# A change to a kernel

A Trainium2 kernel in Tile. Each change is traced through the code before it is run; then its result is given, and at the end why.

## The inputs

From the reference program:

~~~python
D_MODEL = 1024
BATCH = 1
SEQ = 256
DEPTH = 2
HEAD_DIM = 64
N_Q_HEADS = 8
N_KV_HEADS = 2
MIX_WIDTH = N_Q_HEADS * HEAD_DIM
KV_WIDTH = N_KV_HEADS * HEAD_DIM
N_MIXERS = 3
D_FF = 4 * D_MODEL
ROPE_THETA = 10000.0
EPS = 1e-6
NEG_INF = -1e30
Q_BLOCK = 128
IDX_HEADS = 4
IDX_DIM = 64
DSA_TOPK_MAX = 256
SWA_WINDOW = 128
CMP_LEN = 32
CMP_STRIDE = 16
CMP_HIDDEN = 256
SLC_LEN = 64
SLC_TOPN = 16
SLC_Q_BLOCK = 64
NSA_WINDOW = 512
FORCE_SCORE = 1e9
IN_SIZES = (
    MIX_WIDTH, KV_WIDTH, KV_WIDTH, IDX_HEADS * IDX_DIM, IDX_DIM, IDX_HEADS,
    MIX_WIDTH, KV_WIDTH, KV_WIDTH,
    MIX_WIDTH, KV_WIDTH, KV_WIDTH, KV_WIDTH, KV_WIDTH, KV_WIDTH, KV_WIDTH, 3 * N_Q_HEADS,
    N_MIXERS * D_MODEL,
)
D_IN = sum(IN_SIZES)
IN_OFFSETS = tuple(int(o) for o in np.cumsum(IN_SIZES)[:-1])
kernel_name = "hybrid_dsa_swa_nsa_block"
_drawn_inputs = setup_inputs
def setup_inputs(seed: int = 0) -> dict:
    key = jax.random.key(seed)
    ks = jax.random.split(key, 18)
    def nrm(k, shape, scale):
        return jax.random.normal(k, shape, jnp.float32) * scale
    return {
        "x": nrm(ks[0], (BATCH, SEQ, D_MODEL), 1.0),
        "norm_mix": 1.0 + nrm(ks[1], (DEPTH, D_MODEL), 0.1),
        "w_in": nrm(ks[2], (DEPTH, D_MODEL, D_IN), D_MODEL ** -0.5),
        "q_norm": 1.0 + nrm(ks[3], (DEPTH, N_MIXERS, HEAD_DIM), 0.1),
        "k_norm": 1.0 + nrm(ks[4], (DEPTH, N_MIXERS, HEAD_DIM), 0.1),
        "sinks": nrm(ks[5], (DEPTH, N_Q_HEADS), 1.0),
        "cmp_pe_k": nrm(ks[6], (DEPTH, CMP_LEN, HEAD_DIM), 0.1),
        "cmp_pe_v": nrm(ks[7], (DEPTH, CMP_LEN, HEAD_DIM), 0.1),
        "w_ck1": nrm(ks[8], (DEPTH, CMP_LEN * HEAD_DIM, CMP_HIDDEN), (CMP_LEN * HEAD_DIM) ** -0.5),
        "w_ck2": nrm(ks[9], (DEPTH, CMP_HIDDEN, HEAD_DIM), (CMP_HIDDEN / 2) ** -0.5),
        "w_cv1": nrm(ks[10], (DEPTH, CMP_LEN * HEAD_DIM, CMP_HIDDEN), (CMP_LEN * HEAD_DIM) ** -0.5),
        "w_cv2": nrm(ks[11], (DEPTH, CMP_HIDDEN, HEAD_DIM), (CMP_HIDDEN / 2) ** -0.5),
        "w_branch": nrm(ks[12], (DEPTH, N_MIXERS, MIX_WIDTH, D_MODEL), MIX_WIDTH ** -0.5),
        "w_out": nrm(ks[13], (DEPTH, D_MODEL, D_MODEL), D_MODEL ** -0.5),
        "norm_mlp": 1.0 + nrm(ks[14], (DEPTH, D_MODEL), 0.1),
        "w_up": nrm(ks[15], (DEPTH, D_MODEL, D_FF), D_MODEL ** -0.5),
        "w_down": nrm(ks[16], (DEPTH, D_FF, D_MODEL), D_FF ** -0.5),
    }
def setup_inputs(seed=0):
    import zlib
    import numpy as np
    out = dict(_drawn_inputs(seed))
    spreads = {}
    factors = {'sinks': 4.487, 'cmp_pe_k': 6.368, 'q_norm': 2.691}
    for name, (base, spread) in spreads.items():
        noise = np.random.default_rng([zlib.crc32(name.encode()), seed]).standard_normal(out[name].shape)
        drawn = base * np.exp(spread * noise) if base else spread * noise
        out[name] = __import__('jax').numpy.asarray(drawn.astype(out[name].dtype))
    for name, factor in factors.items():
        out[name] = (out[name] * factor).astype(out[name].dtype)
    return out
~~~

## The kernel

This version passes the check below. Parts that the changes do not touch are left out, as marked.

~~~python
from contextlib import ExitStack
import numpy as np
import concourse.bass as bass
import concourse.tile as tile
from concourse import mybir
from concourse._compat import with_exitstack
F32 = mybir.dt.float32
F32R = mybir.dt.float32r
BF16 = mybir.dt.bfloat16
AF = mybir.ActivationFunctionType
ALU = mybir.AluOpType
AX = mybir.AxisListType
PSUM = bass.MemoryType.PSUM
P = 128
T = 256
NT = 2
D = 1024
KC = D // P
HD = 64
DFF = 4096
DEPTH = 2
# ... lines 22 to 27 stand in the diff
O_QC, O_KC, O_VC, O_KS, O_VS, O_KW, O_VW = 1860, 2372, 2500, 2628, 2756, 2884, 3012
O_GC, O_GM = 3140, 3164
C_ID = 0
C_M1 = C_ID + P
C_SW = C_M1 + T
# ... lines 33 to 68 left out
def trunk(ctx: ExitStack, tc: tile.TileContext, A: dict, out: bass.AP):
# ... lines 70 to 75 left out
    lay = mk("lay")
# ... lines 77 to 80 left out
    gmp, pp, ptp, otp = mk("gmp", 3), mk("pp", 2), mk("ptp", 2), mk("otp", 2)
    st, sm = mk("st", 2), mk("sm", 3)
    ps_lin = mk("ps_lin", 4, PSUM)
    ps_s = mk("ps_s", 2, PSUM)
    ps_t = mk("ps_t", 1, PSUM)
    ps_o = mk("ps_o", 1, PSUM)
    uid = [0]
    def til(pool_, shape, dt, tag):
        uid[0] += 1
        return pool_.tile(shape, dt, tag=tag, name=f"{tag}_{uid[0]}")
    def bank(pool_, tag, dt=F32):
        return til(pool_, [P, 512], dt, tag)
    ident = cp.tile([P, P], F32, name="ident")
    act.dma_start(out=ident, in_=A["consts"][:, C_ID:C_ID + P])
    xs = []
    for t in range(NT):
        x_t = cp.tile([P, D], F32, name=f"x{t}")
        xs.append(x_t)
# ... lines 99 to 123 stand in the diff
    dve.tensor_copy(cols, rows_ps[:, :96])
    gcol = cols[:, 0:32].rearrange("p (i l k) -> p i l k", i=2, l=DEPTH)
    pe_t = cols[:, 32:96].rearrange("p (i l a) -> p i l a", i=2, l=DEPTH)
    windows = [cp.tile([P, 8, 66], F32R, name=f"windows{i}") for i in range(2)]
    for w in windows:
        pool.memset(w.bitcast(F32), 0.0)
    nhalf = cp.tile([P, 8], F32, name="nhalf")
    pool.memset(nhalf, -0.5)
# ... lines 132 to 138 left out
    mk_later, mk_sw = masks[:, P:T], masks[:, T:2 * T]
# ... lines 140 to 149 left out
    def wload(src, kk, n):
        raw = til(wraw, [P, 1024], F32, "raw")
# ... lines 152 to 154 left out
    def wsplit(raw2d):
        n = raw2d.shape[-1]
        wh = til(wsp, [P, 512], F32R, "wh")
        wl = til(wsp, [P, 512], F32R, "wl")
        act.copy(wh[:, :n], raw2d)
        dve.tensor_tensor(out=wl[:, :n], in0=raw2d, in1=wh[:, :n].bitcast(F32), op=ALU.subtract)
        return wh[:, :n], wl[:, :n]
    def mm3(ps, ah, al, bh, bl, first, last):
        pe.matmul(ps, lhsT=ah, rhs=bh, start=first, stop=False)
        pe.matmul(ps, lhsT=ah, rhs=bl, start=False, stop=False)
        pe.matmul(ps, lhsT=al, rhs=bh, start=False, stop=last)
    def linear(ps, xh, xl, w, c0, n):
        kc = w.shape[0] // P
# ... lines 168 to 179 stand in the diff
    def transposed_half(src, t, hf, hi, lo, gain=None):
        ps = bank(ps_s, "s")
        for c in range(4):
            k = hf * 4 + c
            pe.transpose(ps[:, c * P:(c + 1) * P], src[:, k * P:(k + 1) * P], ident)
        tk = slice(t * P, (t + 1) * P)
        if gain is None:
            split_psum(hi[:, hf * 4:hf * 4 + 4, tk], lo[:, hf * 4:hf * 4 + 4, tk], ps.rearrange("p (c q) -> p c q", c=4))
# ... lines 188 to 196 left out
    def x_pair():
        return til(lay, [P, KC, T], F32R, "xTh"), til(lay, [P, KC, T], F32R, "xTl")
    def sum_sq(t):
        junk = til(t4p, [P, D], BF16, "t4")
        ss = til(sm, [P, 1], F32, f"ss{t}")
        act.activation(junk, xs[t], AF.Square, accum_out=ss)
        return ss
    xh, xl = x_pair()
    for hf in range(2):
        for t in range(NT):
# ... lines 207 to 222 stand in the diff
            pool.tensor_copy(gs[:, :, 0:32], g[:, l, :, 32:64])
            pool.tensor_copy(gs[:, :, 32:64], g[:, l, :, 0:32])
            for kind, base, gg in (("c", cb, g[:, l]), ("s", sb, gs)):
                tb = til(lay, [P, 3, NT, HD], F32, f"tab{key}{kind}")
                pool.tensor_tensor(
                    out=tb,
                    in0=base[:, None].to_broadcast([P, 3, NT, HD]),
                    in1=gg[:, :, None, :].to_broadcast([P, 3, NT, HD]),
                    op=ALU.mult,
                )
                tabs[key + kind] = tb
        def inv_rms(z, h):
            sq = til(mp, [P, 512], F32, "m")[:, :h * HD]
            act.activation(sq, z, AF.Square)
            ss = til(sm, [P, 8], F32, "qss")[:, :h]
# ... lines 238 to 256 left out
        def q_stack(y, h, dst, t):
            hl = til(hlp, [P, 8, P], F32R, "qhl")
            y3 = y.rearrange("p (h d) -> p h d", h=h)
            act.copy(hl[:, :h, 0:HD], y3)
            dve.tensor_tensor(out=hl[:, :h, HD:P], in0=y3, in1=hl[:, :h, 0:HD].bitcast(F32), op=ALU.subtract)
            for b in range(h // 4):
                ps = bank(ps_t, "t", F32R)
                for i in range(4):
                    pe.transpose(ps[:, i * P:(i + 1) * P], hl[:, b * 4 + i, :], identr)
                act.copy(
                    dst[:, b * 4:b * 4 + 4, t * P:(t + 1) * P],
                    ps.bitcast(F32).rearrange("p (h q) -> p h q", h=4),
                )
        def k_stack(y, h, dst, t):
            hl = til(khp, [P, 2, 192], F32R, "khl")
            y3 = y.rearrange("p (h d) -> p h d", h=h)
            act.copy(hl[:, :h, 0:HD], y3)
            dve.tensor_tensor(out=hl[:, :h, HD:P], in0=y3, in1=hl[:, :h, 0:HD].bitcast(F32), op=ALU.subtract)
            act.copy(hl[:, :h, P:192], hl[:, :h, 0:HD].bitcast(F32))
            ps = bank(ps_t, "t", F32R)
            for i in range(2):
                for g in range(h):
                    pe.transpose(ps[:, (i * h + g) * P:(i * h + g + 1) * P], hl[:, g, i * HD:i * HD + P], identr)
            act.copy(
                dst[:, :, :, t * P:(t + 1) * P],
                ps[:, :2 * h * P].bitcast(F32).rearrange("p (i h q) -> p i h q", i=2, h=h),
            )
        iqT = til(vtp, [P, 4, T], F32R, "iqT")
        ikT = til(vtp, [P, 2, 1, T], F32R, "ikT")
        iw = []
# ... lines 287 to 292 stand in the diff
                w = til(lay, [P, 4], F32, f"iw{t}")
# ... lines 294 to 302 stand in the diff
            m.qT = til(qtp, [P, 8, T], F32R, "qT")
# ... lines 304 to 317 stand in the diff
            act.activation(z.rearrange("p (n d) -> p n d", n=n), src, AF.Copy, scale=rstd[t])
            ss = inv_rms(z, h)
            r = til(sm, [P, 8], F32, "rk")[:, :h]
            pool.tensor_tensor(out=r, in0=ss, in1=nhalf[:, :h], op=ALU.pow)
            y = rope(z, h, tabs["kc"][:, i, t], tabs["ks"][:, i, t])
            y3 = y.rearrange("p (h d) -> p h d", h=h)
            dve.tensor_tensor(out=y3, in0=y3, in1=r[:, :, None].to_broadcast([P, h, HD]), op=ALU.mult)
            return y
        def values(ps, c0, t, dst):
            v = ps[:, c0:c0 + P].rearrange("p (g d) -> p g d", g=2)
            for i in range(2):
                act.activation(dst[:, t, :, i, :], v, AF.Copy, scale=rstd[t])
        def new_v(tag):
            return til(vtp, [P, NT, 2, 2, HD], F32, f"vS{tag}")
        def keys_values(m, c0, i, tag):
            m.kT = til(vtp, [P, 2, 2, T], F32R, f"kT{tag}")
# ... lines 334 to 343 stand in the diff
                w = (t + 1) * P
                per = 512 // w
                sc = til(lay, [P, T], F32, f"score{t}")[:, :w]
                for b in range(4 // per):
                    ps = bank(ps_s, "s")
                    p3 = ps.rearrange("p (h k) -> p h k", h=per)
                    for i in range(per):
                        for j in range(2):
                            pe.matmul(p3[:, i, :], lhsT=iqT[:, b * per + i, t * P:(t + 1) * P], rhs=ikT[:, j, 0, :w], start=j == 0, stop=j == 1)
                    rel = til(t4p, [P, per, w], F32, "t4")
                    act.activation(rel, p3, AF.Relu)
                    for i in range(per):
                        h = b * per + i
                        dve.scalar_tensor_tensor(
# ... lines 358 to 370 stand in the diff
        def scores(ps3, heads, q, t, rhs, mask):
            n, w = ps3.shape[1], ps3.shape[2]
            mw = mask.shape[-1]
            per = n // len(heads)
            for i, h in enumerate(heads):
                for j in range(2):
                    pe.matmul(ps3[:, i * per:(i + 1) * per, :], lhsT=q[:, h, t * P:(t + 1) * P], rhs=rhs(j, h // 4), start=(i == 0 and j == 0), stop=False)
            pe.matmul(ps3[:, :, w - mw:], lhsT=neg_i, rhs=mask[:, None, :].to_broadcast([P, n, mw]), start=False, stop=True)
        def softmax_rows(ps3, rq, sinks=None, gate=None):
# ... lines 380 to 388 left out
            pr = til(pp, [P, 512], F32, "pr")
            p3 = pr.rearrange("p (r k) -> p r k", r=n)
# ... lines 391 to 405 left out
        def turned(pr):
            ps = bank(ps_t, "t")
            for i in range(4):
                pe.transpose(ps[:, i * P:(i + 1) * P], pr[:, i * P:(i + 1) * P], ident)
            pt = til(ptp, [P, 512], F32, "pt")
            act.copy(pt, ps)
            return pt
        def rq_of(m, t, heads):
            return [m.rq[t][:, h:h + 1] for h in heads]
        def new_o():
            return til(otp, [P, 4, T], F32R, "oTh"), til(otp, [P, 4, T], F32R, "oTl")
        def finish_o(po, g, t, o):
            p4 = po.rearrange("p (c a q) -> p c a q", c=2, a=2)
            for a in range(2):
                rr = slice(a * 64, (a + 1) * 64)
                hi = o[0][rr, 2 * g:2 * g + 2, t * P:(t + 1) * P]
                act.copy(hi, p4[rr, :, a, :])
                dve.tensor_tensor(out=o[1][rr, 2 * g:2 * g + 2, t * P:(t + 1) * P], in0=p4[rr, :, a, :], in1=hi.bitcast(F32), op=ALU.subtract)
        def lhs_v(v, kt, g):
            return v[:, kt, g].rearrange("p i d -> p (i d)")
        def attend(m, mask, sinks=False):
            m.o = new_o()
            for t in range(NT):
                w = (t + 1) * P
                nh = 4 // (t + 1)
                for g in range(2):
                    po = None
                    for b in range(4 // nh):
                        h0 = 4 * g + b * nh
                        heads = list(range(h0, h0 + nh))
                        ps = bank(ps_s, "s")
# ... lines 437 to 443 stand in the diff
                        p4 = pt.rearrange("p (i k q) -> p i k q", i=nh, q=P)
                        for kt in range(t + 1):
# ... lines 446 to 452 stand in the diff
            m.kT = til(vtp, [P, 2, 2, 2, T], F32R, "kTC")
# ... lines 454 to 459 stand in the diff
            for t in range(NT):
                src = ps[t].rearrange("p (n s d) -> p n s d", n=2, s=2)[:, :, 0, :]
                vn = til(mp, [P, 512], F32, "m")[:, :P]
                act.activation(vn, ps[t][:, P:2 * P], AF.Copy, scale=rstd[t])
                pe.transpose(pc[:, 256 + t * P:256 + (t + 1) * P], vn, ident)
                values(ps[t], 3 * P, t, m.v[0])
# ... lines 466 to 481 stand in the diff
                act.activation(gt, ps[t][:, 256:280], AF.Tanh, scale=hrstd[t])
# ... lines 483 to 489 stand in the diff
            key, w1, w2 = (("k", "w_ck1", "w_ck2"), ("v", "w_cv1", "w_cv2"))[i]
            w2t = til(t4p, [P, 2, 2, HD], F32, "t4")
            for c in range(2):
                sp.dma_start(out=w2t[:, :, c, :], in_=A[w2][l].rearrange("(j p) d -> p j d", p=P))
            gf = til(mp, [P, 16, 2, 15], F32, "m")
            for g in range(2):
                src = t2[key][:, g, :]
                win = bass.AP(tensor=src.tensor, offset=src.offset, ap=[src.ap[0], [2, 16], [16, 15]])
                dve.tensor_tensor(out=gf[:, :, g, :], in0=win, in1=pe_t[:, i, l, :, None].to_broadcast([P, 16, 15]), op=ALU.add)
            for hb in range(2):
                gs = windows[hb]
                for g in range(2):
                    s3 = gf[:, hb * 8:hb * 8 + 8, g, :]
                    act.copy(gs[:, :, g * 16:g * 16 + 15], s3)
                    dve.tensor_tensor(
# ... lines 505 to 511 stand in the diff
                    A[w1][l][u * 512:(u + 1) * 512, :].rearrange("(k p) n -> p k n", p=P), 4, 256
                ).rearrange("p k n -> p (k n)")
                for v in range(2):
                    wh, wl = wsplit(raw[:, v * 512:(v + 1) * 512])
                    for j in range(2):
                        c = u * 4 + v * 2 + j
                        for w in (wh, wl):
                            pe.matmul(
                                ph[:66, :256], lhsT=windows[c // 8][:, c % 8, :], rhs=w[:, j * 256:(j + 1) * 256],
                                start=(c == 0 and w is wh), stop=(c == 15 and w is wl),
# ... lines 522 to 533 left out
            p3 = bank(ps_lin, "lin")
            if key == "k":
                for j in range(2):
                    pe.matmul(p3[:, :32], lhsT=w2t[:, j].rearrange("p c d -> p (c d)"), rhs=hT[:, j * P:j * P + 32], start=j == 0, stop=j == 1)
                act.copy(kcmp[0:64, 0, :], p3[0:64, :32])
                act.copy(kcmp[64:128, 1, :], p3[64:128, :32])
                dve.tensor_tensor(out=kcmp[0:64, 1, :], in0=p3[0:64, :32], in1=kcmp[0:64, 0, :].bitcast(F32), op=ALU.subtract)
                dve.tensor_tensor(out=kcmp[64:128, 0, :], in0=p3[64:128, :32], in1=kcmp[64:128, 1, :].bitcast(F32), op=ALU.subtract)
            else:
# ... lines 543 to 549 stand in the diff
            cmp_w = []
            for t in range(NT):
                ps = bank(ps_s, "s")
                p3 = ps[:, :P].rearrange("p (h c) -> p h c", h=8)
                pe.matmul(p3, lhsT=neg_i, rhs=masks[:, None, 2 * T + t * 16:2 * T + t * 16 + 16].to_broadcast([P, 8, 16]), start=True, stop=False)
                for h in range(8):
                    for j in range(2):
                        pe.matmul(p3[:, h, :], lhsT=m.qT[:, h, t * P:(t + 1) * P], rhs=kcmp[:, j, (h // 4) * 16:(h // 4) * 16 + 16], start=False, stop=(h == 7 and j == 1))
                mx = til(sm, [P, 8], F32, "mx")
                dve.tensor_reduce(out=mx, in_=p3, axis=AX.X, op=ALU.max, negate=True)
                pr = til(st, [P, 8, 16], F32, "pcmp")
                dve.tensor_tensor(out=pr, in0=p3, in1=mx[:, :, None].to_broadcast([P, 8, 16]), op=ALU.add)
                dve.tensor_tensor(out=pr, in0=pr, in1=m.rq[t][:, :, None].to_broadcast([P, 8, 16]), op=ALU.mult)
                act.activation(pr, pr, AF.Exp)
                den = til(sm, [P, 8], F32, "den")
                dve.tensor_reduce(out=den, in_=pr, axis=AX.X, op=ALU.add)
                dve.reciprocal(den, den)
                dve.tensor_tensor(out=den, in0=den, in1=gates[t][:, 0, :], op=ALU.mult)
                dve.tensor_tensor(out=pr, in0=pr, in1=den[:, :, None].to_broadcast([P, 8, 16]), op=ALU.mult)
                dve.tensor_tensor(out=pr, in0=pr, in1=cst(C_CV + t * 16, 16)[:, None, :].to_broadcast([P, 8, 16]), op=ALU.mult)
                pt = bank(ps_t, "t")
                pe.transpose(pt[:, :P], pr.rearrange("p h c -> p (h c)"), ident)
# ... lines 572 to 585 stand in the diff
                        dst = po[:, b * 256:(b + 1) * 256].rearrange("p (i q) -> p i q", i=2)
                        if t == 0:
                            ps = bank(ps_s, "s")
# ... lines 589 to 614 stand in the diff
            ps = two_banks()
            yield from linear(ps, xh, xl, w_in, O_GM + n * D + hf * 512, 512)
            sg = til(gmp, [P, NT, 512], F32, "sg")
            for t in range(NT):
                act.activation(sg[:, t, :], ps[t], AF.Tanh, scale=hrstd[t])
            dst.append(sg)
        def branch_half(n, hf, m, sg, first):
            ps = two_banks()
            cs = slice(hf * 512, (hf + 1) * 512)
            yield from linear(ps, m.o[0], m.o[1], A["w_branch"][l][n], hf * 512, 512)
            for t in range(NT):
                y = merged[t][:, cs] if first else til(mp, [P, 512], F32, "m")
                dve.scalar_tensor_tensor(out=y, in0=sg[hf][:, t, :], scalar=1.0, in1=ps[t], op0=ALU.add, op1=ALU.mult)
                if not first:
                    dve.tensor_tensor(out=merged[t][:, cs], in0=merged[t][:, cs], in1=y, op=ALU.add)
        def run(*gens):
# ... lines 631 to 666 stand in the diff
        for hf in range(2):
            cs = slice(hf * 512, (hf + 1) * 512)
            ps = two_banks()
            run(linear(ps, mh, ml, A["w_out"][l], hf * 512, 512))
# ... lines 671 to 687 stand in the diff
                for j in range(2):
                    wh, wl = wsplit(raw[:, j, :])
                    k = 2 * a + j
                    for f in range(4):
                        fs = slice(f * P, (f + 1) * P)
                        mm3(ph[f][:, :T], wh[:, fs], wl[:, fs], hh[:, k, :], hl_[:, k, :], k == 0, k == KC - 1)
# ... lines 694 to 704 left out
        def down(gi, a_):
# ... lines 706 to 709 left out
            for n_, (f, hf) in enumerate(order):
                row = gi * 512 + f * P
                if end:
                    if f % 2 == 0:
                        src = A["w_down"][l][row:row + 2 * P, hf * 512:(hf + 1) * 512].rearrange("(k p) n -> p k n", p=P)
                        raw = wload(src, 2, 512)
                    wh, wl = wsplit(raw[:, f % 2, :])
                else:
                    if hf == 0:
                        raw = wload(A["w_down"][l][row:row + P, :].rearrange("p (k n) -> p k n", k=2), 2, 512)
                    wh, wl = wsplit(raw[:, hf, :])
                for t in range(NT):
                    tk = slice(t * P, (t + 1) * P)
                    mm3(acc[hf][t], ah[:, f, tk], al[:, f, tk], wh, wl, gi == 0 and f == 0, end and f == 3)
                if end and f == 3:
                    yield hf
# ... lines 726 to 733 stand in the diff
            cs = slice(hf * 512, (hf + 1) * 512)
            for t in range(NT):
                dve.scalar_tensor_tensor(out=xs[t][:, cs], in0=acc[hf][t], scalar=r2[t], in1=xs[t][:, cs], op0=ALU.mult, op1=ALU.add)
                if l + 1 < DEPTH:
                    transposed_half(xs[t], t, hf, xh, xl, gcol[:, 0, l + 1])
                else:
                    sp.dma_start(out=out[0, t * P:(t + 1) * P, cs], in_=xs[t][:, cs])
_INS = ["x", "norm_mix", "w_in", "q_norm", "k_norm", "sinks", "cmp_pe_k", "cmp_pe_v",
# ... lines 742 to 758 left out
~~~

## The check

Each version is built for the chip and then run in the instruction-level simulator with its race detector on. The run must end, and the outputs must be finite and agree with the reference within bounds. A version can fail by a data race, a semaphore race, a deadlock, NaN or inf, wrong values, a read of memory that it has not written, or a refusal by the build. The simulator fills memory that was never written with NaN and refuses most reads of bytes that still belong to an earlier tile. Tile gives a tile its slot at its first write; tiles of one tag take their slots in the order in which the code first writes them, while other ready work may be reordered; a deadlock over slots is found when the kernel is built.

## Change 1, to the kernel above

~~~diff
--- before.py
+++ after.py
@@ -22,6 +22,11 @@
 EPS = 1e-6
 NEG = -1e30
 GONE = -3e38
+PLAN = (
+    ("iq", 1.6), ("qB", 1.6), ("kB", 1.6), ("k1", 1.6), ("qA", 1.6), ("kA", 1.6), ("k2", 1.6),
+    ("gB0", 1.6), ("c0", 1.6), ("gB1", 1.6), ("c1", 1.6), ("qC", 1.6), ("bB0", 1.6), ("bB1", 1.6),
+    ("gA0", 1.6), ("gA1", 1.6), ("bA0", 1.6), ("bA1", 1.6), ("gC0", 1.6), ("gC1", 1.6),
+)
 ACT_SET = "exp_and_others"
 O_QA, O_KA, O_VA, O_IQ, O_IK, O_IW = 0, 512, 640, 768, 1024, 1088
 O_QB, O_KB, O_VB = 1092, 1604, 1732
@@ -99,25 +104,25 @@
     for hf in range(2):
         for t in range(NT):
             sp.dma_start(out=xs[t][:, hf * 512:(hf + 1) * 512], in_=A["x"][0, t * P:(t + 1) * P, hf * 512:(hf + 1) * 512])
+    act.preload_act_table_set(ACT_SET)
     rows = cp.tile([96, P], F32, name="rows")
     for i, key in enumerate(("norm_mix", "norm_mlp")):
         act.dma_start(out=rows[i * 16:(i + 1) * 16, :], in_=A[key].rearrange("l (k p) -> (l k) p", p=P))
     for i, key in enumerate(("cmp_pe_k", "cmp_pe_v")):
         act.dma_start(out=rows[32 + i * 32:64 + i * 32, :], in_=A[key].rearrange("l (a b) d -> (l a) (b d)", b=2))
     con = cp.tile([P, C_N - P], F32, name="con")
-    act.dma_start(out=con, in_=A["consts"][:, P:])
+    pool.dma_start(out=con, in_=A["consts"][:, P:])
     def cst(c0, n):
         return con[:, c0 - P:c0 - P + n]
     qn = cp.tile([P, DEPTH, 3, HD], F32, name="qn")
     kn = cp.tile([P, DEPTH, 3, HD], F32, name="kn")
     for dst, src in ((qn, "q_norm"), (kn, "k_norm")):
-        act.dma_start(
+        pool.dma_start(
             out=dst.rearrange("p l m d -> p (l m d)"),
             in_=A[src].rearrange("l m d -> (l m d)")[None, :].to_broadcast([P, DEPTH * 3 * HD]),
         )
     sink = cp.tile([P, DEPTH * 8], F32, name="sink")
-    act.dma_start(out=sink, in_=A["sinks"].rearrange("l h -> (l h)")[None, :].to_broadcast([P, DEPTH * 8]))
-    act.preload_act_table_set(ACT_SET)
+    pool.dma_start(out=sink, in_=A["sinks"].rearrange("l h -> (l h)")[None, :].to_broadcast([P, DEPTH * 8]))
     rows_ps = bank(ps_o, "o")
     pe.transpose(rows_ps[:, :96], rows, ident[:96, :96])
     cols = cp.tile([P, 96], F32, name="cols")
@@ -168,12 +173,13 @@
         src = w[:, c0:c0 + n].rearrange("(a k p) n -> a p k n", p=P, k=2)
         for a in range(kc // 2):
             raw = wload(src[a], 2, n)
-            for j in range(2):
-                wh, wl = wsplit(raw[:, j, :])
-                k = 2 * a + j
-                for t in range(NT):
-                    tk = slice(t * P, (t + 1) * P)
-                    mm3(ps[t][:, :n], xh[:, k, tk], xl[:, k, tk], wh, wl, k == 0, k == kc - 1)
+            parts = [wsplit(raw[:, j, :]) for j in range(2)]
+            steps = [(j, t) for j in range(2) for t in range(NT)]
+            if a == kc // 2 - 1:
+                steps = [(j, t) for t in range(NT) for j in range(2)]
+            for j, t in steps:
+                k, tk = 2 * a + j, slice(t * P, (t + 1) * P)
+                mm3(ps[t][:, :n], xh[:, k, tk], xl[:, k, tk], *parts[j], k == 0, k == kc - 1)
             yield
     def two_banks():
         return [bank(ps_lin, "lin") for _ in range(NT)]
@@ -207,16 +213,15 @@
             transposed_half(xs[t], t, hf, xh, xl, gcol[:, 0, 0])
     for l in range(DEPTH):
         w_in = A["w_in"][l]
-        rstd, hrstd = [], []
-        for t in range(NT):
-            ss = sum_sq(t)
-            v = til(sm, [P, 1], F32, f"ms{t}")
-            pool.tensor_scalar(out=v, in0=ss, scalar1=1.0 / D, scalar2=EPS, op0=ALU.mult, op1=ALU.add)
-            r = til(lay, [P, 2], F32, f"rstd{t}")
-            pool.tensor_tensor(out=r[:, 0:1], in0=v, in1=nhalf[:, 0:1], op=ALU.pow)
-            pool.tensor_scalar(out=r[:, 1:2], in0=r[:, 0:1], scalar1=0.5, scalar2=None, op0=ALU.mult)
-            rstd.append(r[:, 0:1])
-            hrstd.append(r[:, 1:2])
+        rs = [til(lay, [P, 2], F32, f"rstd{t}") for t in range(NT)]
+        rstd, hrstd = [r[:, 0:1] for r in rs], [r[:, 1:2] for r in rs]
+        def scales():
+            for t in range(NT):
+                v = sum_sq(t)
+                pool.tensor_scalar(out=v, in0=v, scalar1=1.0 / D, scalar2=EPS, op0=ALU.mult, op1=ALU.add)
+                pool.tensor_tensor(out=rstd[t], in0=v, in1=nhalf[:, 0:1], op=ALU.pow)
+                pool.tensor_scalar(out=hrstd[t], in0=rstd[t], scalar1=0.5, scalar2=None, op0=ALU.mult)
+                yield 1.0
         tabs = {}
         for key, g in (("q", qn), ("k", kn)):
             gs = til(zp, [P, 512], F32, "z")[:, :3 * HD].rearrange("p (m d) -> p m d", m=3)
@@ -287,6 +292,8 @@
         def indexer():
             ps = two_banks()
             yield from linear(ps, xh, xl, w_in, O_IQ, 324)
+            posts.append(indexer_post(ps))
+        def indexer_post(ps):
             for t in range(NT):
                 z = til(zp, [P, 512], F32, "z")[:, :320]
                 act.activation(z, ps[t][:, :320], AF.Copy, scale=rstd[t])
@@ -294,9 +301,10 @@
                 dve.tensor_scalar(out=w, in0=ps[t][:, 320:324], scalar1=rstd[t], scalar2=0.0625, op0=ALU.mult, op1=ALU.mult)
                 iw.append(w)
                 y = rope(z, 5, cb[:, t], sb[:, t])
+                yield 1.0
                 q_stack(y[:, :256], 4, iqT, t)
                 k_stack(y[:, 256:320], 1, ikT, t)
-                yield
+                yield 1.5
         class Mixer:
             pass
         def queries(m, c0, i):
@@ -304,14 +312,18 @@
             m.rq = [til(lay, [P, 8], F32, f"rq{i}{t}") for t in range(NT)]
             ps = two_banks()
             yield from linear(ps, xh, xl, w_in, c0, 512)
+            posts.append(queries_post(m, i, ps))
+        def queries_post(m, i, ps):
             for t in range(NT):
                 z = til(zp, [P, 512], F32, "z")
                 act.activation(z, ps[t], AF.Copy, scale=rstd[t])
                 y = rope(z, 8, tabs["qc"][:, i, t], tabs["qs"][:, i, t])
+                yield 1.2
+                q_stack(y, 8, m.qT, t)
+                yield 1.4
                 ss = inv_rms(z, 8)
                 pool.tensor_tensor(out=m.rq[t], in0=ss, in1=nhalf, op=ALU.pow)
-                q_stack(y, 8, m.qT, t)
-                yield
+                yield 0.6
         def key_rows(src, t, i, n):
             h = 2 * n
             z = til(zp, [P, 512], F32, "z")[:, :h * HD]
@@ -334,10 +346,14 @@
             m.v = new_v(tag)
             ps = two_banks()
             yield from linear(ps, xh, xl, w_in, c0, 256)
+            posts.append(keys_values_post(m, i, ps))
+        def keys_values_post(m, i, ps):
             for t in range(NT):
                 values(ps[t], P, t, m.v)
-                k_stack(key_rows(ps[t][:, None, 0:P], t, i, 1), 2, m.kT, t)
-                yield
+                y = key_rows(ps[t][:, None, 0:P], t, i, 1)
+                yield 1.2
+                k_stack(y, 2, m.kT, t)
+                yield 0.8
         drop = []
         def top_keys():
             for t in range(NT):
@@ -358,13 +374,13 @@
                             out=sc, in0=rel[:, i, :], scalar=iw[t][:, h:h + 1], in1=nmask[:, T - w:] if h == 0 else sc,
                             op0=ALU.mult, op1=ALU.add,
                         )
-                yield
+                yield 1.5
                 for r in range(8):
                     m8 = til(sm, [P, 8], F32, f"m8{t}")
                     dve.max(out=m8, in_=sc)
                     dve.match_replace(out=sc, in_to_replace=m8, in_values=sc, imm_value=GONE)
-                    if r % 4 == 3:
-                        yield
+                    if r % 2 == 1:
+                        yield 0.8 if t == 0 else 1.3
                 dr = til(lay, [P, T], BF16, f"drop{t}")[:, :w]
                 dve.scalar_tensor_tensor(out=dr, in0=sc, scalar=-2e38, in1=m1f[:, T - w:], op0=ALU.is_gt, op1=ALU.add)
                 drop.append(dr)
@@ -437,7 +453,9 @@
                         p3 = ps.rearrange("p (r k) -> p r k", r=nh)
                         scores(p3, heads, m.qT, t, lambda j, g_: m.kT[:, j, g_, :w], mask[t])
                         sk = nsink[:, l * 8 + h0:l * 8 + h0 + nh] if sinks else None
-                        pt = turned(softmax_rows(p3, rq_of(m, t, heads), sk))
+                        pr = softmax_rows(p3, rq_of(m, t, heads), sk)
+                        yield 1.2
+                        pt = turned(pr)
                         if po is None:
                             po = bank(ps_o, "o")
                         dst = po[:, b * nh * P:(b + 1) * nh * P].rearrange("p (i q) -> p i q", i=nh)
@@ -446,7 +464,7 @@
                             pe.matmul(dst, lhsT=lhs_v(m.v, kt, g), rhs=p4[:, :, kt, :], start=kt == 0, stop=kt == t)
                         if b == 4 // nh - 1:
                             finish_o(po, g, t, m.o)
-                        yield
+                        yield 0.6
         C = Mixer()
         t2, gates = {}, []
         def branch_keys_1(m):
@@ -454,6 +472,8 @@
             m.v = [new_v(f"C{b}") for b in range(2)]
             ps = two_banks()
             yield from linear(ps, xh, xl, w_in, O_KC, 512)
+            posts.append(branch_keys_1_post(m, ps))
+        def branch_keys_1_post(m, ps):
             for key in ("k", "v"):
                 t2[key] = til(t4p, [P, 2, T], F32, "t4")
             pc = bank(ps_lin, "lin")
@@ -466,16 +486,18 @@
                 y = key_rows(src, t, 2, 2)
                 pe.transpose(pc[:, t * P:(t + 1) * P], y[:, 0:P], ident)
                 k_stack(y[:, P:2 * P], 2, m.kT[:, :, 0], t)
-                yield
+                yield 2.2
             for i, key in enumerate(("k", "v")):
                 for g in range(2):
                     src = pc[g * 64:(g + 1) * 64, i * T:(i + 1) * T]
                     act.copy(t2[key][0:64, g, :], src)
                     dve.tensor_copy(t2[key][64:128, g, 0:T - 1], src[:, 1:T])
-            yield
+            yield 1.4
         def branch_keys_2(m):
             ps = two_banks()
             yield from linear(ps, xh, xl, w_in, O_KW, 280)
+            posts.append(branch_keys_2_post(m, ps))
+        def branch_keys_2_post(m, ps):
             for t in range(NT):
                 values(ps[t], P, t, m.v[1])
                 gt = til(lay, [P, 24], F32, f"gate{t}")
@@ -483,7 +505,7 @@
                 pool.tensor_scalar(out=gt, in0=gt, scalar1=0.5, scalar2=0.5, op0=ALU.mult, op1=ALU.add)
                 gates.append(gt.rearrange("p (h b) -> p b h", b=3))
                 k_stack(key_rows(ps[t][:, None, 0:P], t, 2, 1), 2, m.kT[:, :, 1], t)
-                yield
+                yield 2.2
         kcmp = til(vtp, [P, 2, 32], F32R, "kcmp")
         vcmp = til(vtp, [P, P], F32, "vcmp")
         def compress(i):
@@ -505,7 +527,6 @@
                         out=gs[:, :, 32 + g * 16:32 + g * 16 + 15], in0=s3,
                         in1=gs[:, :, g * 16:g * 16 + 15].bitcast(F32), op=ALU.subtract,
                     )
-            yield
             ph = bank(ps_lin, "lin")
             for u in range(4):
                 raw = wload(
@@ -543,7 +564,6 @@
                 for j in range(2):
                     pe.matmul(p3[:, :P], lhsT=hT[:, j * P:(j + 1) * P], rhs=w2t[:, j].rearrange("p c d -> p (c d)"), start=j == 0, stop=j == 1)
                 act.copy(vcmp, p3[:, :P])
-            yield
         def attend_three(m):
             m.o = new_o()
             bm = cst(C_BM, 8)
@@ -572,14 +592,16 @@
                 pcT = til(lay, [P, P], F32, f"pcT{t}")
                 act.copy(pcT, pt[:, :P])
                 cmp_w.append(pcT)
-                yield
+                yield 1.5
             for t in range(NT):
                 for g in range(2):
                     po = bank(ps_o, "o")
-                    ch = til(ptp, [P, 4, P], F32, "pt")
-                    for i in range(4):
-                        dve.tensor_scalar(out=ch[:, i, :], in0=cmp_w[t], scalar1=bm[:, 4 * g + i:4 * g + i + 1], scalar2=None, op0=ALU.mult)
-                    pe.matmul(po, lhsT=vcmp, rhs=ch.rearrange("p i q -> p (i q)"), start=True, stop=False)
+                    def finish(po=po, t=t, g=g):
+                        ch = til(ptp, [P, 4, P], F32, "pt")
+                        for i in range(4):
+                            dve.tensor_scalar(out=ch[:, i, :], in0=cmp_w[t], scalar1=bm[:, 4 * g + i:4 * g + i + 1], scalar2=None, op0=ALU.mult)
+                        pe.matmul(po, lhsT=vcmp, rhs=ch.rearrange("p i q -> p (i q)"), start=False, stop=True)
+                        finish_o(po, g, t, m.o)
                     for b in range(2):
                         heads = [4 * g + 2 * b, 4 * g + 2 * b + 1]
                         h0 = heads[0]
@@ -589,26 +611,30 @@
                             q4 = ps.rearrange("p (r k) -> p r k", r=4)
                             scores(q4, heads, m.qT, 0, lambda j, g_: m.kT[:, j, :, g_, 0:P], mk_later)
                             gt = gates[0][:, 1:3, h0:h0 + 2].rearrange("p b h -> p h b")
-                            pt = turned(softmax_rows(q4, rq_of(m, 0, heads), gate=gt))
+                            pr = softmax_rows(q4, rq_of(m, 0, heads), gate=gt)
+                            yield 1.2
+                            pt = turned(pr)
                             p4 = pt.rearrange("p (i b q) -> p i b q", i=2, b=2)
                             for br in range(2):
-                                pe.matmul(dst, lhsT=lhs_v(m.v[br], 0, g), rhs=p4[:, :, br, :], start=False, stop=(b == 1 and br == 1))
+                                pe.matmul(dst, lhsT=lhs_v(m.v[br], 0, g), rhs=p4[:, :, br, :], start=(b == 0 and br == 0), stop=False)
                             if b == 1:
-                                finish_o(po, g, t, m.o)
-                            yield
+                                finish()
+                            yield 0.7
                         else:
                             for br in range(2):
                                 ps = bank(ps_s, "s")
                                 q3 = ps.rearrange("p (r k) -> p r k", r=2)
                                 scores(q3, heads, m.qT, 1, lambda j, g_: m.kT[:, j, br, g_, :], mk_later)
                                 gt = gates[1][:, 1 + br, h0:h0 + 2, None]
-                                pt = turned(softmax_rows(q3, rq_of(m, 1, heads), gate=gt))
+                                pr = softmax_rows(q3, rq_of(m, 1, heads), gate=gt)
+                                yield 1.2
+                                pt = turned(pr)
                                 p4 = pt.rearrange("p (i k q) -> p i k q", i=2, k=2)
                                 for kt in range(2):
-                                    pe.matmul(dst, lhsT=lhs_v(m.v[br], kt, g), rhs=p4[:, :, kt, :], start=False, stop=(b == 1 and br == 1 and kt == 1))
+                                    pe.matmul(dst, lhsT=lhs_v(m.v[br], kt, g), rhs=p4[:, :, kt, :], start=(b == 0 and br == 0 and kt == 0), stop=False)
                                 if b == 1 and br == 1:
-                                    finish_o(po, g, t, m.o)
-                                yield
+                                    finish()
+                                yield 0.7
         both = til(lay, [P, KC, T], F32, "hTh").rearrange("p (t a) q -> p t (a q)", t=NT)
         merged = [both[:, t, :] for t in range(NT)]
         def gate_half(n, hf, dst):
@@ -631,36 +657,57 @@
             for g in gens:
                 for _ in g:
                     pass
-        def weave(main, side, every):
-            n = 0
-            for g in main:
-                for _ in g:
-                    n += 1
-                    if n % every == 0:
-                        next(side, None)
+        posts, rest = [], []
+        credit = [0.0]
+        def side():
+            for queue in (posts, rest):
+                while queue:
+                    c = next(queue[0], None)
+                    if c is not None:
+                        return c
+                    queue.pop(0)
+            return 0.0
+        def need(*gens):
+            while any(g in queue for g in gens for queue in (posts, rest)):
+                side()
         MA, MB = Mixer(), Mixer()
         sgA, sgB, sgC = [], [], []
-        run(indexer(), queries(MB, O_QB, 1), keys_values(MB, O_KB, 1, "B"))
-        side = top_keys()
-        weave([queries(MA, O_QA, 0), keys_values(MA, O_KA, 0, "A")], side, 2)
-        run(side)
-        side = attend(MB, (mk_later, mk_sw), sinks=True)
-        weave([gate_half(1, 0, sgB), gate_half(1, 1, sgB)], side, 1)
-        run(side)
-        side = attend(MA, drop)
-        weave([queries(C, O_QC, 2), branch_keys_1(C), branch_keys_2(C), compress(0), compress(1)], side, 3)
-        run(side)
-        side = attend_three(C)
-        weave([
-            branch_half(1, 0, MB, sgB, True), branch_half(1, 1, MB, sgB, True),
-            gate_half(0, 0, sgA), gate_half(0, 1, sgA),
-            branch_half(0, 0, MA, sgA, False), branch_half(0, 1, MA, sgA, False),
-            gate_half(2, 0, sgC), gate_half(2, 1, sgC),
-        ], side, 2)
-        run(side)
+        tops, atB, atA, atC = top_keys(), attend(MB, (mk_later, mk_sw), sinks=True), attend(MA, drop), attend_three(C)
+        stream = {
+            "iq": lambda: indexer(), "qB": lambda: queries(MB, O_QB, 1), "kB": lambda: keys_values(MB, O_KB, 1, "B"),
+            "qA": lambda: queries(MA, O_QA, 0), "kA": lambda: keys_values(MA, O_KA, 0, "A"),
+            "qC": lambda: queries(C, O_QC, 2), "k1": lambda: branch_keys_1(C), "k2": lambda: branch_keys_2(C),
+            "c0": lambda: compress(0), "c1": lambda: compress(1),
+        }
+        for hf in range(2):
+            for key, n, m, sg in (("A", 0, MA, sgA), ("B", 1, MB, sgB), ("C", 2, C, sgC)):
+                stream[f"g{key}{hf}"] = lambda n=n, hf=hf, sg=sg: gate_half(n, hf, sg)
+                stream[f"b{key}{hf}"] = lambda n=n, hf=hf, m=m, sg=sg: branch_half(n, hf, m, sg, n == 1)
+        before = {"qC": [atB], "bB0": [atB], "bA0": [atA], "bC0": [atC], "bB1": [atB], "bA1": [atA]}
+        after = ((tops, {"iq"}), (atB, {"qB", "kB"}), (atA, {"qA", "kA"}), (atC, {"qC", "k1", "k2", "c0", "c1"}))
+        opened, done = set(), set()
+        posts.append(scales())
+        for name, rate in PLAN:
+            while len(posts) > 1 or (posts and name in ("c0", "c1")):
+                side()
+            need(*before.get(name, ()))
+            for _ in stream[name]():
+                credit[0] += rate
+                while credit[0] > 0:
+                    c = side()
+                    if not c:
+                        credit[0] = 0.0
+                        break
+                    credit[0] -= c
+            done.add(name)
+            for g, wants in after:
+                if wants <= done and g not in opened:
+                    opened.add(g)
+                    rest.append(g)
+        need(atC)
         mh, ml = x_pair()
         for hf in range(2):
-            run(branch_half(2, hf, C, sgC, False))
+            run(stream[f"bC{hf}"]())
             for t in range(NT):
                 transposed_half(merged[t], t, hf, mh, ml)
         hh, hl_ = til(lay, [P, KC, T], F32R, "hTh"), til(lay, [P, KC, T], F32R, "hTl")
@@ -671,17 +718,10 @@
             for t in range(NT):
                 dve.scalar_tensor_tensor(out=xs[t][:, cs], in0=ps[t], scalar=0.5, in1=xs[t][:, cs], op0=ALU.mult, op1=ALU.add)
                 transposed_half(xs[t], t, hf, hh, hl_, gcol[:, 1, l])
-        r2 = []
-        for t in range(NT):
-            ss = sum_sq(t)
-            r = til(lay, [P, 1], F32, f"r2{t}")
-            dve.tensor_scalar(out=r, in0=ss, scalar1=1.0 / D, scalar2=EPS, op0=ALU.mult, op1=ALU.add)
-            dve.reciprocal(r, r)
-            r2.append(r)
-        acc = [[bank(ps_lin, "lin") for _ in range(NT)] for _ in range(2)]
         NG = DFF // 512
         def up(gi):
-            ph = [bank(p_, t_) for p_, t_ in ((ps_s, "s"), (ps_s, "s"), (ps_t, "t"), (ps_o, "o"))]
+            L, S, X, O = (ps_lin, "lin"), (ps_s, "s"), (ps_t, "t"), (ps_o, "o")
+            ph = [bank(*b) for b in ((L, L, X, O) if gi == 0 else (S, S, L, L) if gi == 1 else (S, S, X, O))]
             src = A["w_up"][l][:, gi * 512:(gi + 1) * 512].rearrange("(a k p) n -> a p k n", p=P, k=2)
             for a in range(KC // 2):
                 raw = wload(src[a], 2, 512)
@@ -726,8 +766,17 @@
         prev = up(0)
         for gi in range(1, NG):
             nxt = up(gi)
+            if gi == 1:
+                acc = [[bank(ps_lin, "lin") for _ in range(NT)] for _ in range(2)]
             run(down(gi - 1, prev))
             prev = nxt
+        r2 = []
+        for t in range(NT):
+            ss = sum_sq(t)
+            r = til(lay, [P, 1], F32, f"r2{t}")
+            dve.tensor_scalar(out=r, in0=ss, scalar1=1.0 / D, scalar2=EPS, op0=ALU.mult, op1=ALU.add)
+            dve.reciprocal(r, r)
+            r2.append(r)
         if l + 1 < DEPTH:
             xh, xl = x_pair()
         for hf in down(NG - 1, prev):
~~~

### Trace

1. Hunks, in order.
 - `PLAN` is added: 20 streams at rate 1.6.
 - `act.preload_act_table_set` moves up; `con`, `qn`, `kn`, `sink` load from `pool.dma_start`.
 - `linear` splits both halves of `raw` first (tags wh, wl), then orders the last trip t-major.
 - The rstd work becomes the generator `scales`, with `v` in place on tag ss.
 - The mixers' second halves become `*_post` generators in `posts`; yields carry costs.
 - `attend` and `attend_three` yield between softmax and `turned` (tags pr, t, pt, o).
 - In `attend_three` the compressed matmul moves last; start and stop flags on `po` change.
 - `weave` gives way to `side`, `need`, `PLAN`.
 - `r2` moves after the `gi` loop; `acc` is taken at `gi == 1`; `up` takes lin banks for gi 0 and 1.

2. Loads. Are the pool DMAs legal? All are HBM to SBUF in one dtype, with a plain or a repeated source and a plain destination. The DMA page of the Trainium skill allows plain copies from GpSimd and a broadcast source. `rows` and `ident` keep their queue, and Tile orders every reader.

3. `linear`, kc = 8. Trips a = 0..2 run (0,0),(0,1),(1,0),(1,1); a = 3 runs k = 6,7 for t = 0, then for t = 1. `k == 0` opens each bank once and `k == 7` closes it. With kc = 4, a = 0 is j-major and a = 1 is t-major, also right. Two wh and two wl tiles are now live together. `wsp`'s buffer count is in left-out lines; one buffer would deadlock, two suffice. That cannot be settled here.

4. `scales` against its readers. Who writes `rstd` before `indexer_post` reads it? `posts.append(scales())` precedes the loop. In iq the first yield gives 1.6: t = 0 costs 1.0, t = 1 costs 1.0, credit is -0.4. The second gives 1.2, `scales` is exhausted and popped, both queues are empty and credit is 0. `indexer_post` is appended only after iq, behind it. The write to `hrstd` precedes every Tanh in code too.

5. Queue order. `side` always takes `posts` before `rest`, one generator at a time. After iq, tops opens, but `indexer_post` stands in `posts`, so iqT, ikT and `iw` are complete before `top_keys` starts. atB opens after kB with kB's post ahead of it. atA opens after kA and sits behind tops and atB in FIFO order, so `drop` has two entries. atC opens after qC, with qC's post first and c0, c1 run already. c0 and c1 drain all posts, so `t2` exists. k2's post is drained there as well, so `gates` is filled.

6. `need`. qC needs atB, so qT sees at most two live mixers (A and C), as with the old order (B and A, then A and C). bA0 needs atA. `need(atC)` comes before the bC streams, and by then atC has been put in `rest`.

7. lin slots, four. In stream N+1 at most one post is pending: two banks of N plus two of N+1. The exception is `branch_keys_1_post`, which adds `pc`. During qA: k1 ps0, ps1, qA ps0, ps1, then `pc` as the fifth. Does `pc` wait on something that waits on `pc`? Its first writer is a transpose of `vn`. ps0 of k1 is read by `vn`, by `values` and by `key_rows`' first ACTIVATE; none of those reads `pc`. They may run ahead of the blocked transpose, so ps0 is released and `pc` gets its slot. For kA, the k1 post is drained in code first, and `pc` ends with the t2 copies, which do not depend on kA. No cycle. In c0 and c1, `ph` and `p3` meet no pending post.

8. t4 slots. t2 holds two from k1 until the compressions, and `w2t` needs a third, which the earlier order needed also. `rel` of tops shares these slots, but by the costs it is first written ahead of t2. It is transient between two yields, and nothing that frees t2 or `w2t` waits for it. By the costs, tops' second `rel` comes before c0. At worst this delays.

9. New yields with live tiles. After softmax `pr` is live, tag pr, two buffers. Posts and streams do not print a use of pp, and `rest` runs only its head. `po` is live across yields in bank o with one buffer; other printed users are `up` and the prologue. z and y live across yields in `queries_post` meet only a stream's linear, or bB0 and bB1, which take no m tile because `first` is true.

10. `po` flags, t = 1, g = 0. b = 0, br = 0, kt = 0 starts on columns 0..255: the PSUM page of the Trainium skill says this clears the bits of the whole 2 KiB bank. The following three matmuls add on 0..255. For b = 1 the first matmul has start False on columns 256..511: bits clear, so it overwrites; the rest add. Then `finish` adds vcmp over 512 columns, with every bit set. t = 0 behaves alike with br only. Could b = 1 slip ahead of b = 0? Its `pt` comes from the single t bank after b = 0's `turned`, and both write the one bank of one tile, `po`, from TensorE: Tile keeps such a pair in the queue order of the code, and TensorE's writes land in issue order. `finish` binds po, t, g by default and is called in the same trip of t and g; `ch` takes a pt slot, and the earlier `pt` there needs nothing from it.

11. MLP banks. gi 0: lin, lin, t, o. gi 1: s, s, lin, lin. Then four `acc` lin tiles, first written in `down(0)`, after `up(1)` in code; they wait for up's banks to be emptied, which does not need `acc`. gi 2 onward: s, s, t, o. `acc` exists before the first `run(down(...))`. `start` is still gi == 0 and f == 0.

12. `r2` late. xs was finished by the `w_out` loop and changes next in the last `down`, after `r2`. Lines 694 to 704 of `up` are unseen; the printed use of `r2` is only the final scale.

13. Names. Stream lambdas bind n, hf, m, sg as defaults; the `rhs` lambdas run inside `scores` before a yield. Rebinding `g`, `m`, `key` at trunk level reaches no printed closure that lacks its own.

14. Weighing. No fault is found on printed lines. The riskiest new access is b = 1's unstarted write into `po`; `start=(b == 0 and br == 0 and kt == 0)`, which clears the whole bank, closes it. Residual risk lies in `wsp`'s depth and other slot counts, as a deadlock at build. Forecast: it should pass.

Verdict before the run: it passes the check (chance of passing: 82 in 100).

### Result

The version passed the check.

## Why change 1 passed

A near version read memory that it had not written, or went out of bounds:

~~~text
RuntimeError: Attempt to read data for sbuf tensor vcmp_25_248 (id: 42) accessed memory that's uninitialized
~~~

From that version to this one (the hunks that bear on the fault; 7 others are left out):

~~~diff
--- before.py
+++ after.py
@@ -23,5 +23,9 @@
 NEG = -1e30
 GONE = -3e38
-RATE = 1.7
+PLAN = (
+    ("iq", 1.6), ("qB", 1.6), ("kB", 1.6), ("k1", 1.6), ("qA", 1.6), ("kA", 1.6), ("k2", 1.6),
+    ("gB0", 1.6), ("c0", 1.6), ("gB1", 1.6), ("c1", 1.6), ("qC", 1.6), ("bB0", 1.6), ("bB1", 1.6),
+    ("gA0", 1.6), ("gA1", 1.6), ("bA0", 1.6), ("bA1", 1.6), ("gC0", 1.6), ("gC1", 1.6),
+)
 ACT_SET = "exp_and_others"
 O_QA, O_KA, O_VA, O_IQ, O_IK, O_IW = 0, 512, 640, 768, 1024, 1088
@@ -664,42 +668,45 @@
                     queue.pop(0)
             return 0.0
-        def main(*gens):
-            for g in gens:
-                for _ in g:
-                    credit[0] += RATE
-                    while credit[0] > 0:
-                        c = side()
-                        if not c:
-                            credit[0] = 0.0
-                            break
-                        credit[0] -= c
-        def finish_posts():
-            while posts:
+        def need(*gens):
+            while any(g in queue for g in gens for queue in (posts, rest)):
                 side()
-        def finish_all():
-            while side():
-                pass
         MA, MB = Mixer(), Mixer()
         sgA, sgB, sgC = [], [], []
-        main(indexer(), queries(MB, O_QB, 1), keys_values(MB, O_KB, 1, "B"))
-        rest.append(top_keys())
-        main(queries(MA, O_QA, 0), keys_values(MA, O_KA, 0, "A"))
-        rest.append(attend(MB, (mk_later, mk_sw), sinks=True))
-        main(gate_half(1, 0, sgB), gate_half(1, 1, sgB), queries(C, O_QC, 2))
-        finish_all()
-        rest.append(attend(MA, drop))
-        main(branch_half(1, 0, MB, sgB, True), branch_half(1, 1, MB, sgB, True), branch_keys_1(C), branch_keys_2(C), gate_half(0, 0, sgA))
-        finish_posts()
-        main(compress(0))
-        rest.append(attend_three(C))
-        main(gate_half(0, 1, sgA), compress(1))
-        main(
-            branch_half(0, 0, MA, sgA, False), branch_half(0, 1, MA, sgA, False),
-            gate_half(2, 0, sgC), gate_half(2, 1, sgC),
-        )
-        finish_all()
+        tops, atB, atA, atC = top_keys(), attend(MB, (mk_later, mk_sw), sinks=True), attend(MA, drop), attend_three(C)
+        stream = {
+            "iq": lambda: indexer(), "qB": lambda: queries(MB, O_QB, 1), "kB": lambda: keys_values(MB, O_KB, 1, "B"),
+            "qA": lambda: queries(MA, O_QA, 0), "kA": lambda: keys_values(MA, O_KA, 0, "A"),
+            "qC": lambda: queries(C, O_QC, 2), "k1": lambda: branch_keys_1(C), "k2": lambda: branch_keys_2(C),
+            "c0": lambda: compress(0), "c1": lambda: compress(1),
+        }
+        for hf in range(2):
+            for key, n, m, sg in (("A", 0, MA, sgA), ("B", 1, MB, sgB), ("C", 2, C, sgC)):
+                stream[f"g{key}{hf}"] = lambda n=n, hf=hf, sg=sg: gate_half(n, hf, sg)
+                stream[f"b{key}{hf}"] = lambda n=n, hf=hf, m=m, sg=sg: branch_half(n, hf, m, sg, n == 1)
+        before = {"qC": [atB], "bB0": [atB], "bA0": [atA], "bC0": [atC], "bB1": [atB], "bA1": [atA]}
+        after = ((tops, {"iq"}), (atB, {"qB", "kB"}), (atA, {"qA", "kA"}), (atC, {"qC", "k1", "k2", "c0", "c1"}))
+        opened, done = set(), set()
+        posts.append(scales())
+        for name, rate in PLAN:
+            while len(posts) > 1 or (posts and name in ("c0", "c1")):
+                side()
+            need(*before.get(name, ()))
+            for _ in stream[name]():
+                credit[0] += rate
+                while credit[0] > 0:
+                    c = side()
+                    if not c:
+                        credit[0] = 0.0
+                        break
+                    credit[0] -= c
+            done.add(name)
+            for g, wants in after:
+                if wants <= done and g not in opened:
+                    opened.add(g)
+                    rest.append(g)
+        need(atC)
         mh, ml = x_pair()
         for hf in range(2):
-            run(branch_half(2, hf, C, sgC, False))
+            run(stream[f"bC{hf}"]())
             for t in range(NT):
                 transposed_half(merged[t], t, hf, mh, ml)
~~~

The place most easily broken is the read of `vcmp` in `finish`: `pe.matmul(po, lhsT=vcmp, ...)`. Only `compress(1)` writes that tile, at its end: `act.copy(vcmp, p3[:, :P])`. Interleaving is done while Python emits code, so the read must be emitted after the write.

The line that ensures this is `(atC, {"qC", "k1", "k2", "c0", "c1"})` with `if wants <= done`. `c1` enters `done` only when its generator is exhausted, so `atC` reaches `rest` after the copy. In `PLAN`, `c0` and `c1` also precede `qC`, the last name wanted.

The near version ran `main(compress(0))`, then `rest.append(attend_three(C))`, then `main(gate_half(0, 1, sgA), compress(1))`. `side()` could therefore emit a `finish` before `compress(1)` reached its copy. The message names `vcmp` as uninitialized; it does not name the reading instruction, which is likely that matmul, the only printed reader. The earlier kernel was protected because `compress(1)` was in the weave before `side = attend_three(C)`.

The deciding rule, that memory must be written before it is read, comes from the check and the message; the writer and reader come from the code.

The trace in hindsight. The forecast was right. Step 5 decided it: "atC opens after qC, with qC's post first and c0, c1 run already", which covers `vcmp` without naming it. Step 14 instead ranks the unstarted write into `po` as riskiest; its flags do hold: one start, three adds on columns 0 to 255, an overwrite on 256 to 511, then `vcmp` over 512 columns. No step that the verdict rests on is false. Step 3's "one buffer would deadlock" does not follow: the matmuls that read the first pair wait for nothing from the second, so by the reordering rule that step 7 uses they could run and free the slot. Recounted: the credit of -0.4 then 1.2 in step 4, and five lin tiles against four slots in step 7. Step 3 left `wsp`'s depth open, step 8 relied on an unprinted t4 depth, and step 12 on unseen lines of `up`; the pass settles these for the build and simulator. Nothing was run on a chip.

To carry over. When generators are interleaved while the code is emitted, list every tile a side generator reads, `vcmp` here, and check that the condition which opens it, or the order of the queues, has every write of such a tile emitted before the read.
